# A change to a kernel

A Trainium2 kernel in raw Bass. Each change is traced through the code before it is run; then its result is given, and at the end why.

## The inputs

From the reference program:

~~~python
D_MODEL = 1024
BATCH = 1
SEQ = 256
DEPTH = 1
D_MIX = D_MODEL
MLA_HEADS = 8
MLA_NOPE = 64
MLA_ROPE = 32
MLA_V = 64
MLA_Q_RANK = 384
MLA_KV_RANK = 256
ROPE_BASE = 10000.0
MOBA_HEADS = 8
MOBA_HEAD_DIM = 64
MOBA_BLOCK = 256
MOBA_TOPK = 3
Q_BLOCK = 128
D_FF = 2816
FFN_RES = 0.5
EPS = 1e-6
NEG_INF = -1e30
IN_SPLITS = (MLA_Q_RANK, MLA_KV_RANK, MLA_ROPE,
             MOBA_HEADS * MOBA_HEAD_DIM, MOBA_HEADS * MOBA_HEAD_DIM, MOBA_HEADS * MOBA_HEAD_DIM)
D_IN = sum(IN_SPLITS)
D_CAT = MLA_HEADS * MLA_V + MOBA_HEADS * MOBA_HEAD_DIM
DEPTH_2 = 2
CHUNK = 64
N_MIXERS = 4
NORM_EPS = 1e-6
PLE_DIM = 256
SSD_D_INNER = 2 * D_MODEL
SSD_HEAD_DIM = 64
SSD_HEADS = SSD_D_INNER // SSD_HEAD_DIM
SSD_GROUPS = 4
SSD_HEADS_PER_GROUP = SSD_HEADS // SSD_GROUPS
SSD_STATE = 128
SSD_CONV = 4
SSD_CONV_DIM = SSD_D_INNER + 2 * SSD_GROUPS * SSD_STATE
SSD_IN_DIM = SSD_D_INNER + SSD_CONV_DIM + SSD_HEADS
RET_HEADS = 4
RET_QK_DIM = D_MODEL // RET_HEADS
DIFF_HEADS = 8
def setup_inputs(seed=0):
    out = dict(first_inputs(seed))
    for name, value in second_inputs(seed + 1).items():
        if name != "x":
            out[name + "_2"] = value
    return out
def setup_inputs(seed=0):
    import zlib
    import numpy as np
    out = dict(_drawn_inputs(seed))
    spreads = {}
    factors = {'ffn1_norm': 4.05,
     'mix_norm': 4.4,
     'mla_q_norm': 8.0,
     'mla_kv_norm': 8.0,
     'ffn2_norm': 5.013,
     'ffn_norm_2': 5.385,
     'ple_norm_2': 5.606,
     'ret_norm_2': 3.23}
    for name, (base, spread) in spreads.items():
        noise = np.random.default_rng([zlib.crc32(name.encode()), seed]).standard_normal(out[name].shape)
        drawn = base * np.exp(spread * noise) if base else spread * noise
        out[name] = __import__('jax').numpy.asarray(drawn.astype(out[name].dtype))
    for name, factor in factors.items():
        out[name] = (out[name] * factor).astype(out[name].dtype)
    return out
~~~

## The kernel

This version passes the check below. Parts that the changes do not touch are left out, as marked.

~~~python
from contextlib import ExitStack
import numpy as np
import concourse.bass as bass
from concourse import mybir
ALU = mybir.AluOpType
ACT = mybir.ActivationFunctionType
AX_X = mybir.AxisListType.X
F32 = mybir.dt.float32
F32R = mybir.dt.float32r
I32 = mybir.dt.int32
U32 = mybir.dt.uint32
P = 128
S = 256
NT = S // P
D = 1024
KD = D // P
# ... lines 17 to 19 left out
BANK = 512
FF = 2816
PAIRS = FF // (2 * P)
UNIT = 2048
RING = 4
HIGHS = 3
# ... lines 26 to 29 left out
LATENT = Q_RANK + KV_RANK + ROPE
# ... lines 31 to 41 left out
GROUP = DI // SSD_GROUPS
# ... lines 43 to 45 left out
for head in range(SSD_HEADS):
    if step < SSD_GROUPS * KD and head - 1 not in Z_DONE_AT:
        Z_STEP_OF_HEAD[head] = step
        step += 1
        if step % KD == 0:
            Z_DONE_AT[head] = step // KD - 1
assert step == SSD_GROUPS * KD
# ... lines 53 to 60 left out
EARLY_ROWS = 8
HEAD_AT = {3: 4, 4: 20, 5: 36, 6: 52, 7: 68}
HEAD_SLOTS = KD
PROJ_AT, PROJ_SLOTS = 92, 8
PAIRS_APART = 5
C_ID, C_TRI, C_STRI = 0, 128, 256
C_MASK = 384
C_MASKT = C_MASK + TRI
C_INV = C_MASKT + TRI
C_IOTA = C_INV + HALF
C_EPS = C_IOTA + TOPK
C_END = C_EPS + 1
R_DECAY = 0
R_COS = R_DECAY + RET_HEADS * TRI
R_SIN = R_COS + S
R_END = R_SIN + S
V_QN, V_KVN, V_DTB, V_ALOG, V_SKIP, V_END = 0, 384, 640, 672, 704, 736
(N_FFN1, N_MIX, N_FFN2, N_FINAL1, N_SSD, N_PEER0, N_PLE0, N_RET, N_PEER1, N_PLE1, N_FINAL) = range(11)
# ... lines 79 to 85 stand in the diff
TILE_BANKS = {N_PLE0: ((0, 1), (2, 3)), N_RET: ((4, 6), (5, 7)), N_PLE1: ((0, 1), (2, 3))}
HALF_KD = KD // 2
ADD_AT = PEER_HEADS * TOPK + 3
SQUARE_AT, SCALE_AT, TURN_AT, HIGH_AT = ADD_AT + 4, ADD_AT + 8, ADD_AT + 11, ADD_AT + 12
LOW_AT = HIGH_AT + HALF_KD
H_OF = {N_MIX: 1, N_FFN2: 2, N_FINAL1: 3, N_PEER0: 4, N_PLE0: 5, N_RET: 6, N_PEER1: 7, N_PLE1: 8, N_FINAL: 9}
U_FFN = 3 * PAIRS
U_MIX = 3 + 4 + 2 + 2 + 1 + 4
U_SSD = 1 + CONV_PAIRS + 8 + 8
U_PEER = 1 + 8
U_PLE = 4 + 1
U_RET = 8 + 8 + 8 + 8
A_FFN1 = 0
A_MIX = A_FFN1 + U_FFN
A_FFN2 = A_MIX + U_MIX
A_SSD = A_FFN2 + U_FFN
A_PEER0 = A_SSD + U_SSD
# ... lines 103 to 109 left out
SPLIT_NO = {u: i for i, u in enumerate(SPLIT_UNITS)}
# ... lines 111 to 138 left out
def build(nc, x, pos_row, pos_col, consts_d, ret_consts_d, vecs_d, gains_d, gain_cols_d, wide_d, units_d, conv_d, pt_d, uv0, uv1, out):
    with ExitStack() as ctx:
        def sb(name, shape, dt=F32):
            return ctx.enter_context(nc.sbuf_tensor(name, shape, dt))
        def sem(name):
            return ctx.enter_context(nc.semaphore(name))
# ... lines 145 to 151 left out
        xT = (sb("xT_hi", [P, KD, S], F32R),
              sb("xT_lo", [P, KD, S], F32R))
        lw, w_lo = twins("lw", [P, RING, UNIT])
        w_hi = sb("w_hi", [P, HIGHS, UNIT], F32R)
        gain = sb("gain", [P, 2, D])
        gain_col = sb("gain_col", [P, len(T_OF), KD])
        warm = sb("warm", [P, N_FINAL + 3])
# ... lines 159 to 193 left out
        def parts(offsets, name, *dims):
            return [region(offsets, f"{name}_{part}", *dims, place=arena_rounded) for part in ("hi", "lo")]
# ... lines 196 to 297 left out
        sel_i = sb("sel_i", [P, 2, TOPK])
        neg_top = sb("neg_top", [P, 1])
        exps = sb("exps", [P, TOPK])
        exp_sum = sb("exp_sum", [P, 1])
        exp_inv = sb("exp_inv", [P, 1])
        expert = [sb(f"expert{i}", [P, TOPK], U32) for i in range(2)]
        weight = [sb(f"weight{i}", [P, TOPK]) for i in range(2)]
        hid = [sb(f"hid{i}", [P, TOPK]) for i in range(2)]
        act_h = [sb(f"act_h{i}", [P, TOPK]) for i in range(2)]
        x_loaded = [sem(f"x_loaded{i}") for i in range(NT)]
        gain_col_loaded = sem("gain_col_loaded")
        consts_loaded = sem("consts_loaded")
        vecs_loaded = sem("vecs_loaded")
        pos_loaded = sem("pos_loaded")
        conv_loaded = sem("conv_loaded")
        pt_loaded = sem("pt_loaded")
        gain_loaded = [sem(f"gain_loaded{i}") for i in range(2)]
# ... lines 315 to 320 stand in the diff
        stored = sem("stored")
        dve_order = sem("dve_order")
        act_order = sem("act_order")
        h_ready = sem("h_ready")
        squared = sem("squared")
        root_ready = sem("root_ready")
        normed = sem("normed")
        turned = sem("turned")
        tile_turned = sem("tile_turned")
        tile_act = sem("tile_act")
        tile_dve = sem("tile_dve")
        first_tile = sem("first_tile")
        gate_first = sem("gate_first")
        xT_act = sem("xT_act")
        xT_dve = sem("xT_dve")
        silu_done = sem("silu_done")
        h_product = sem("h_product")
# ... lines 338 to 432 left out
        pT_low = sem("pT_low")
        def seg_of(i):
            return bank[i // 2 % 2][:, i % 2 * S:(i % 2 + 1) * S]
        block = ctx.enter_context(nc.Block())
        def wait_h(eng, n, t):
            if n == N_FFN1:
                eng.wait_ge(x_loaded[t], 16)
            elif n == N_SSD:
                eng.wait_ge(normed, 2 * N_FINAL1 + t + 1)
            else:
                eng.wait_ge(h_ready, 2 * (H_OF[n] - 1) + t + 1)
        def wait_gain(eng, n):
            eng.wait_ge(gain_loaded[ROW_OF[n] % 2], 16 * (ROW_OF[n] // 2 + 1))
        @block.sync
        def _(sp):
            def load_unit(u, slot, stored=0):
                sp.dma_start(lw[:, slot, :], units_d[u + stored]).then_inc(lw_loaded[slot], 16)
# ... lines 450 to 455 stand in the diff
                with sp.Fori(0, turns) as i:
                    for u in range(first, first + RING):
                        sp.wait_ge(lw_used, RING * i + (u - RING + 1))
                        load_unit(RING * i + u, u % RING, stored)
                for u in range(first + turns * RING, end):
                    sp.wait_ge(lw_used, u - RING + 1)
                    load_unit(u, u % RING, stored)
            loaded = RING
            for layer, first in enumerate((A_PLE0 + 1, A_PLE1 + 1)):
                if layer == 1:
                    load_units(loaded, A_RET)
                    load_units(A_RET, A_RET + 8, 8)
                    load_units(A_RET + 8, A_RET + 16, -8)
                    loaded = A_RET + 16
                load_units(loaded, first)
                sp.wait_ge(row_landed[SLOTS - 2], 16 * (layer + 1) * (ROWS * TOPK // SLOTS))
                loaded = first
            load_units(loaded, UNITS)
            for t in range(NT):
                sp.wait_ge(normed, 2 * N_FINAL + t + 1)
                sp.dma_start(out[t * P:(t + 1) * P], xn[:, t, :]).then_inc(stored, 16)
            sp.wait_ge(stored, NT * 16)
# ... lines 478 to 521 left out
            for j in range(1, peeled + 1):
                body(j, 0)
            with eng.Fori(0, (PAIRS - 1) // 4) as i:
                for e in range(4):
                    body(peeled + 1 + e, i)
        @block.scalar
        def _(act):
            n_act = [0]
            def link(ins):
                n_act[0] += 1
                ins.then_inc(act_order, 1)
                act.wait_ge(act_order, n_act[0])
            def copy(o, i):
                return nc.scalar.activation(o, i, ACT.Copy)
            units_split = [0]
            def high_part(u, i=0):
                no = SPLIT_NO[u]
# ... lines 539 to 544 stand in the diff
                    if u not in WHOLE:
                        high_part(u)
                units_split[0] = max(units_split[0], min(last, UNITS))
            def multiplied(n, ahead=AHEAD):
                split(n + ahead)
                act.wait_ge(lw_used, n)
            def load_gain(n):
                act.dma_start(gain[:, ROW_OF[n] % 2, :], gains_d[ROW_OF[n]].partition_broadcast(P)).then_inc(gain_loaded[ROW_OF[n] % 2], 16)
            def square_root_table(i):
# ... lines 554 to 559 stand in the diff
                for t in range(NT):
                    wait_h(act, n, t)
                    nc.scalar.activation(xn[:, t, :], h[:, t, :], ACT.Square, accum_out=ss[:, t:t + 1]).then_inc(squared, 1)
                    act.wait_ge(squared, NT * n + t + 1)
                    nc.scalar.activation(rt[:, t:t + 1], ss[:, t:t + 1], ACT.Sqrt, bias=eps, scale=1.0 / D).then_inc(root_ready, 1)
                split(ahead)
                if n == N_FFN1:
                    act.wait_ge(gain_col_loaded, 16)
                if n in T_OF:
                    for b in range(4):
                        act.wait_ge(turned, 4 * WHOLE_NO[n] + b + 1)
                        for e in range(2):
                            k = 2 * b + e
                            ins = nc.scalar.activation(xT[0][:, k, :], bank[TURN_BANK + b][:, e * S:(e + 1) * S], ACT.Identity,
                                                       scale=gain_col[:, T_OF[n], k:k + 1])
                        ins.then_inc(xT_act, 1)
            def sigmoid_table(i):
                nc.scalar.activation(warm[:, i:i + 1], ident[:, 0:1], ACT.Sigmoid)
            def root_tile(n, t):
# ... lines 579 to 581 left out
                nc.scalar.activation(rt[:, t:t + 1], ss[:, t:t + 1], ACT.Sqrt, bias=eps, scale=1.0 / D).then_inc(root_ready, 1)
            def high_tile(n, t, ks=range(KD)):
                for k in ks:
                    half, at = k // HALF_KD, k % HALF_KD
                    if at == 0:
                        act.wait_ge(tile_turned, 2 * TILE_NO[n, t] + half + 1)
                    ins = nc.scalar.activation(xT[0][:, k, t * P:(t + 1) * P], bank[TILE_BANKS[n][t][half]][:, at * P:(at + 1) * P],
# ... lines 589 to 591 left out
            def ffn(f):
                first = (A_FFN1, A_FFN2)[f]
                def silu(j, i=0):
                    act.wait_ge(lw_used, i * 12 + (first + (3 * j + 1 if j else 2)))
                    for ft in range(2):
                        nc.scalar.activation(sg[:, j % 2, ft, :], bank[2 * (j % 2) + ft][:, 0:S], ACT.Silu).then_inc(silu_done, 1)
# ... lines 598 to 614 left out
            def attention():
                multiplied(A_MIX + 3)
                copy(u1[:, 0, 0:LATENT // 2], bank[0][:, 0:LATENT // 2])
                copy(u1[:, 0, LATENT // 2:], bank[1][:, 0:LATENT // 2]).then_inc(latent_act, 1)
                for i in range(0, 4, 2):
                    multiplied(A_MIX + 3 + i + 1)
                    copy(mqkT[:, 2 * i:2 * i + 2, :], bank[4 + i][:, :].rearrange("p (k s) -> p k s", s=S)).then_inc(mqk_act, 1)
# ... lines 622 to 631 left out
                nc.scalar.activation(lrt[:, :, :], lms[:, :, :], ACT.Sqrt).then_inc(lat_root, 1)
                multiplied(A_MIX + 9)
                for t in range(NT):
                    copy(mv[:, t, :], bank[t][:, :]).then_inc(mv_act, 1)
                for i, n in enumerate((2, 2, 1)):
                    act.wait_ge(cT_done, i + 1)
                    copy(cT[0][:, 2 * i:2 * i + n, :], bank[2 + i][:, 0:n * S].rearrange("p (k s) -> p k s", s=S)).then_inc(cT_act, 1)
                multiplied(A_MIX + 11)
                for t in range(NT):
                    for c in range(2):
                        copy(q[:, t, 4 * c:4 * c + 4, :], bank[(5, 6, 7, 2)[2 * t + c]][:, 0:4 * QK].rearrange("p (h c) -> p h c", c=QK)).then_inc(q_act, 1)
                multiplied(A_MIX + 12)
                for t in range(NT):
                    for c in range(2):
                        src = bank[(0, 1, 3, 4)[2 * t + c]][:, :].rearrange("p (h c) -> p h c", c=NOPE + VD)
                        copy(kf[:, t, 4 * c:4 * c + 4, 0:NOPE], src[:, :, 0:NOPE]).then_inc(kv_act, 1)
                        copy(vv[:, t, 4 * c:4 * c + 4, :], src[:, :, NOPE:]).then_inc(kv_act, 1)
                for i in range(0, 8, 2):
                    act.wait_ge(qkT_done, i + 1)
                    dst = (qT, kT)[i // 4]
                    copy(dst[0:QK, 2 * (i % 4):2 * (i % 4) + 2, :], bank[i][0:QK, :].rearrange("p (h s) -> p h s", s=S)).then_inc(qkT_act, 1)
# ... lines 653 to 661 left out
                def probT_copy(g):
# ... lines 663 to 665 left out
                    copy(probT[:, g % SOFT_RING, :], bank[2 + g % 2][:, 0:TRI]).then_inc(pT_ready, 1)
# ... lines 667 to 672 left out
                for b in range(4):
                    act.wait_ge(catT_done, b + 1)
                    copy(xT[0][:, 2 * b:2 * b + 2, :], bank[b][:, :].rearrange("p (k s) -> p k s", s=S)).then_inc(catT_act, 1)
                split(A_FFN2 + AHEAD)
            def group_root(m, g):
                act.wait_ge(grp_mean, 4 * m + g + 1)
                nc.scalar.activation(grt[:, :, g:g + 1], gms[:, :, g:g + 1], ACT.Sqrt).then_inc(grp_root, 1)
            def group_turn(m):
                dst = (yT, roT)[m]
                for i in range(8):
                    act.wait_ge(yT_done, 8 * m + i + 1)
                    copy(dst[0][:, 2 * i:2 * i + 2, :], bank[TURN_BANKS[m][i]][:, :].rearrange("p (k s) -> p k s", s=S)).then_inc(yT_act, 1)
# ... lines 685 to 687 left out
            def ssd():
# ... lines 689 to 691 left out
                copy(dt_turned[0:SSD_HEADS, :], bank[6][0:SSD_HEADS, 0:S]).then_inc(dt_moved, 1)
# ... lines 693 to 715 left out
                def xs_copy(i):
                    act.wait_ge(xs_done, i + 1)
                    copy(xs[:, :, 2 * P * i:2 * P * (i + 1)], bank[4 + i % 2][:, :].rearrange("p (t n) -> p t n", t=NT)).then_inc(xs_ready, 1)
# ... lines 719 to 728 left out
                for g in range(SSD_GROUPS):
                    act.wait_ge(cb_done, g + 1)
                    copy(cb[:, g, :], bank[2 + g][:, 0:TRI]).then_inc(cb_ready, 1)
# ... lines 732 to 738 left out
                def gate(c):
                    act.wait_ge(lw_used, A_SSD + 1 + CONV_PAIRS + 2 * (c + 1))
                    for t in range(NT):
                        copy(z[:, t, c * BANK:(c + 1) * BANK], bank[6 + t][:, :]).then_inc(z_ready, 1)
                def silu(c):
                    act.wait_ge(z_ready, NT * (c + 1))
                    for t in range(NT):
                        part = z[:, t, c * BANK:(c + 1) * BANK]
                        nc.scalar.activation(part, part, ACT.Silu).then_inc(z_gated, 1)
# ... lines 748 to 774 left out
            def retention():
                for c in range(4):
                    multiplied(A_RET + 2 * (c + 1))
                    copy(rv[:, 0, c * BANK:(c + 1) * BANK], bank[4 + 2 * (c % 2)][:, :]).then_inc(rv_act, 1)
# ... lines 779 to 801 left out
            def peer_keys(layer):
# ... lines 803 to 805 left out
                copy(wide[:, :], lw[:, first % RING, :]).then_inc(lw_used, 1)
                act.dma_start(pt_whole, pt_d[:, layer]).then_inc(pt_loaded, 16)
            def peer(layer):
                first = (A_PEER0, A_PEER1)[layer]
                def queries(i):
# ... lines 811 to 813 left out
                    copy(pqT[:, i % 2], bank[4 + i % 2][:, :].rearrange("p (k s) -> p k s", s=S)).then_inc(pq_act, 1)
                def scores(i):
                    act.wait_ge(score_done, 8 * layer + i + 1)
                    src = bank[6 + i % 2][:, :].rearrange("p (t k) -> p t k", t=NT)
                    for t in ((slice(0, NT),) if i < 7 else (slice(0, 1), slice(1, 2))):
                        dst = score[:, 0:ROWS, :].rearrange("p (t r) k -> p t r k", t=NT)[:, t, i, :]
                        copy(dst, src[:, t, :]).then_inc(score_act, 1)
# ... lines 821 to 830 left out
                def beside(slot):
# ... lines 832 to 838 left out
                    if slot == PROJ_AT - 8:
                        split((A_PLE0, A_PLE1)[layer] + 1)
                        act.wait_ge(pt_loaded, 16 * (layer + 1))
                        copy(pT[0], pt_whole).then_inc(pT_high, 1)
                    if slot == SQUARE_AT:
                        root_tile((N_PLE0, N_PLE1)[layer], 0)
                    if HIGH_AT <= slot < HIGH_AT + KD:
# ... lines 846 to 856 left out
            def ple(layer):
# ... lines 858 to 884 left out
                if layer == 0:
                    high_tile(N_RET, 0, range(HALF_KD))
                    split(A_RET + 2)
                    high_tile(N_RET, 0, range(HALF_KD, KD))
# ... lines 889 to 896 left out
            norm(N_FFN1, A_FFN1 + 1)
# ... lines 898 to 902 left out
            load_gain(N_PEER0)
            ffn(0)
            norm(N_MIX)
            attention()
            norm(N_FFN2)
            ffn(1)
            norm(N_FINAL1)
            norm(N_SSD)
            load_gain(N_PEER1)
            ssd()
            norm(N_PEER0)
            peer_keys(0)
            peer(0)
            load_gain(N_FINAL)
            ple(0)
            retention()
            norm(N_PEER1)
            peer_keys(1)
            peer(1)
            ple(1)
        @block.vector
        def _(dve):
            n_dve = [0]
            V = nc.vector
            def link(ins):
                n_dve[0] += 1
# ... lines 929 to 936 stand in the diff
            def split(last):
                for u in range(units_split[0], min(last, UNITS)):
                    if u not in WHOLE:
                        low_part(u)
                units_split[0] = max(units_split[0], min(last, UNITS))
            def multiplied(n):
                split(n + AHEAD)
                dve.wait_ge(lw_used, n)
            def low_of(parts, ks, src):
                return V.tensor_tensor(parts[1][:, ks, :], src.rearrange("p (k s) -> p k s", s=S), parts[0][:, ks, :].bitcast(F32),
                                       ALU.subtract)
            def norm(n, ahead=0):
                for t in range(NT):
                    dve.wait_ge(root_ready, NT * n + t + 1)
                    link(V.reciprocal(rs[:, t:t + 1], rt[:, t:t + 1]))
                    if n in T_OF:
                        V.tensor_scalar(xn[:, t, :], h[:, t, :], rs[:, t:t + 1], None, ALU.mult).then_inc(normed, 1)
                    else:
                        dst = h if n == N_FINAL1 else xn
                        if t == 0:
# ... lines 957 to 967 stand in the diff
                            ins = V.scalar_tensor_tensor(xT[1][:, k, :], bank[TURN_BANK + b][:, e * S:(e + 1) * S], gain_col[:, T_OF[n], k:k + 1],
                                                         xT[0][:, k, :].bitcast(F32), ALU.mult, ALU.subtract)
                        ins.then_inc(xT_dve, 1)
            def scale_tile(n, t):
                dve.wait_ge(root_ready, NT * n + t + 1)
                link(V.reciprocal(rs[:, t:t + 1], rt[:, t:t + 1]))
                if n == N_FINAL:
                    if t == 0:
                        wait_gain(dve, n)
                    V.scalar_tensor_tensor(xn[:, t, :], h[:, t, :], rs[:, t:t + 1], gain[:, ROW_OF[n] % 2, :],
                                           ALU.mult, ALU.mult).then_inc(normed, 1)
                else:
                    V.tensor_scalar(xn[:, t, :], h[:, t, :], rs[:, t:t + 1], None, ALU.mult).then_inc(normed, 1)
            def low_tile(n, t, ks=range(KD)):
                for k in ks:
                    half, at = k // HALF_KD, k % HALF_KD
                    if at == 0:
                        dve.wait_ge(tile_act, 2 * TILE_NO[n, t] + half + 1)
                    ins = V.scalar_tensor_tensor(xT[1][:, k, t * P:(t + 1) * P], bank[TILE_BANKS[n][t][half]][:, at * P:(at + 1) * P],
                                                 gain_col[:, T_OF[n], k:k + 1], xT[0][:, k, t * P:(t + 1) * P].bitcast(F32),
                                                 ALU.mult, ALU.subtract)
# ... lines 989 to 993 left out
            def add_to_h(sources, scale=None, last=True):
                for i, (b, t, c) in enumerate(sources):
                    part = h[:, t, c:c + BANK]
                    if scale is None:
                        ins = V.tensor_tensor(part, bank[b][:, :], part, ALU.add)
                    else:
                        ins = V.scalar_tensor_tensor(part, bank[b][:, :], scale, part, ALU.mult, ALU.add)
# ... lines 1001 to 1008 left out
            def ffn(f):
                first = (A_FFN1, A_FFN2)[f]
                def hidden(j, i=0):
                    pairs = PAIRS * f + j
                    for ft in range(2):
                        dve.wait_ge(silu_done, i * 8 + (2 * pairs + ft + 1))
                        if ft == 0 and pairs:
                            dve.wait_ge(hT_ready, i * 4 + pairs)
                        V.tensor_tensor(h_full[:, ft, :], sg[:, j % 2, ft, :], bank[2 * (j % 2) + ft][:, S:2 * S],
# ... lines 1018 to 1021 left out
                    V.tensor_tensor(hT[1][:, j % 2], h_full[:, :, :], hT[0][:, j % 2].bitcast(F32), ALU.subtract).then_inc(hT_ready, 1)
# ... lines 1023 to 1036 left out
            def positions():
# ... lines 1038 to 1045 left out
                for t, a, n in spans:
                    link(V.tensor_scalar(far[:, a:a + n], pos_hi[:, 0:n], pos_hi[:, S + t:S + t + 1], 65536.0, ALU.subtract, ALU.mult))
                    link(V.scalar_tensor_tensor(dist[:, a:a + n], pos_lo[:, 0:n], pos_lo[:, S + t:S + t + 1], far[:, a:a + n],
                                                ALU.subtract, ALU.add))
# ... lines 1050 to 1055 left out
                for part in parts + (float(2 * np.pi - sum(parts)),):
                    link(V.scalar_tensor_tensor(ang[:, :, :], turns[:, :, :], -part, ang[:, :, :], ALU.mult, ALU.add))
# ... lines 1058 to 1061 left out
            def rope(x1, x2, shape):
# ... lines 1063 to 1073 left out
                V.tensor_tensor(x1, tmp[0], tmp[1], ALU.subtract)
                return V.tensor_tensor(x2, tmp[2], tmp[3], ALU.add)
            def attention():
# ... lines 1077 to 1093 left out
                for i, n in enumerate((2, 2, 1)):
                    dve.wait_ge(cT_act, i + 1)
                    low_of(cT, slice(2 * i, 2 * i + n), bank[2 + i][:, 0:n * S]).then_inc(cT_dve, 1)
# ... lines 1097 to 1108 left out
                def normalise(m):
                    heads = slice(m * HEADS, (m + 1) * HEADS)
# ... lines 1111 to 1138 left out
                for b in range(4):
                    dve.wait_ge(catT_act, b + 1)
                    low_of(xT, slice(2 * b, 2 * b + 2), bank[b][:, :]).then_inc(catT_dve, 1)
# ... lines 1142 to 1148 left out
            def group_norm(m, g, src, gate):
# ... lines 1150 to 1153 left out
                for t in range(NT):
                    part = src[:, t, g * GROUP:(g + 1) * GROUP]
                    ins = V.scalar_tensor_tensor(part, part, grs[:, t, g:g + 1], wide[:, g * GROUP:(g + 1) * GROUP], ALU.mult, ALU.mult)
                    if gate is not None:
                        link(ins)
                        ins = V.tensor_tensor(part, part, gate[:, t, g * GROUP:(g + 1) * GROUP], ALU.mult)
                    ins.then_inc(grp_ready, 1)
            def group_out(m, src, gate=None):
                dst = (yT, roT)[m]
                def low(g):
                    for i in (2 * g, 2 * g + 1):
                        dve.wait_ge(yT_act, 8 * m + i + 1)
                        low_of(dst, slice(2 * i, 2 * i + 2), bank[TURN_BANKS[m][i]][:, :]).then_inc(yT_dve, 1)
# ... lines 1167 to 1180 left out
            def ssd():
# ... lines 1182 to 1191 left out
                link(V.scalar_tensor_tensor(rest, one, -1.0, e, ALU.add, ALU.subtract))
# ... lines 1193 to 1195 left out
                link(V.tensor_tensor(rest, log, rest, ALU.subtract))
                link(V.scalar_tensor_tensor(dt, raw, 0.0, rest, ALU.max, ALU.add))
                V.scalar_tensor_tensor(a, dt, -1.0, ssd_a[:, :].unsqueeze(1).to_broadcast([P, NT, SSD_HEADS]), ALU.mult, ALU.mult).then_inc(a_ready, 1)
                def cums():
# ... lines 1200 to 1202 left out
                    both, low = slice(0, 2 * SSD_HEADS), slice(SSD_HEADS, 2 * SSD_HEADS)
                    link(V.tensor_copy(cumT[both], bank[7][both, P:P + S]))
                    V.tensor_tensor(cumT[low], bank[7][low, P:P + S], cumT[low].bitcast(F32), ALU.subtract).then_inc(cum_ready, 1)
# ... lines 1206 to 1234 left out
                def carry(g):
                    part = slice(g * GROUP, (g + 1) * GROUP)
                    heads = slice(g * HEADS_OF_GROUP, (g + 1) * HEADS_OF_GROUP)
                    dve.wait_ge(carry_done, g + 1)
                    dve.wait_ge(skip_ready, NT)
                    link(V.tensor_tensor(by_head(carried[:, part]), by_head(bank[2 + g][:, :]),
                                         from_start[:, heads].unsqueeze(2).to_broadcast([P, HEADS_OF_GROUP, SSD_P]), ALU.mult))
                    V.tensor_tensor(y[:, 1, part], y[:, 1, part], carried[:, part], ALU.add).then_inc(carry_added, 1)
                def gate_y(g, tiles=range(NT)):
# ... lines 1244 to 1247 left out
                    for t in tiles:
                        part = y[:, t, g * GROUP:(g + 1) * GROUP]
                        link(V.tensor_tensor(part, bank[2 + 2 * (g % 2) + t][:, :], part, ALU.add))
                        V.tensor_tensor(part, part, z[:, t, g * GROUP:(g + 1) * GROUP], ALU.mult).then_inc(y_gated, 1)
# ... lines 1252 to 1272 left out
            def retention():
# ... lines 1274 to 1277 left out
                for i in range(8):
# ... lines 1279 to 1284 left out
                    V.tensor_tensor(dst[:, 2 * (i % 4), :], by_cos[:, 0, :], by_sin[:, 1, :], ALU.subtract)
# ... lines 1286 to 1304 left out
            def peer(layer):
# ... lines 1306 to 1312 left out
                def sums(of, n):
                    half = n // EARLY_ROWS
                    shape = [P, half, n, EARLY_ROWS]
                    return V.tensor_tensor(of[:, 0:n * n].rearrange("p (c a b) -> p c a b", c=half, a=n),
                                           top_v[:, 0, 0:n].unsqueeze(1).unsqueeze(3).to_broadcast(shape),
                                           top_v[:, 1, 0:n].rearrange("p (c b) -> p c b", c=half).unsqueeze(2).to_broadcast(shape), ALU.add)
# ... lines 1319 to 1321 left out
                def first_pick():
                    flat = [cand[:, i].rearrange("p a b -> p (a b)") for i in range(2)]
                    whole, early, late = slice(0, TOPK), slice(0, EARLY_ROWS), slice(EARLY_ROWS, TOPK)
# ... lines 1325 to 1434 left out
                row_gain((N_PEER0, N_PEER1)[layer], 0)
                weigh(0, 0)
                def beside(slot):
# ... lines 1438 to 1442 left out
                    if slot == PROJ_AT - 5:
                        dve.wait_ge(pT_high, layer + 1)
                        V.tensor_tensor(pT[1], pt_whole, pT[0].bitcast(F32), ALU.subtract).then_inc(pT_low, 1)
                    if slot == PROJ_AT + PROJ_SLOTS + 4:
                        row_gain((N_PEER0, N_PEER1)[layer], 1)
# ... lines 1448 to 1451 left out
                    if LOW_AT <= slot < LOW_AT + KD:
# ... lines 1453 to 1456 left out
                def two_rows(first, i, slots):
                    tile = first // PEER_HEADS
                    for par in range(2):
                        row = first + par
                        ahead = pick(i * 2 + (row + 1), 1 - par)
# ... lines 1462 to 1464 left out
                        for k in range(TOPK):
# ... lines 1466 to 1471 left out
                            n = next(ahead, None)
                            if k >= 1:
# ... lines 1474 to 1476 left out
                                n = next(ahead, None)
# ... lines 1478 to 1484 left out
            def ple(layer):
                n, first = (N_PLE0, N_PLE1)[layer], (A_PLE0, A_PLE1)[layer] + 1
                def gated(c, t):
                    part = slice(c * BANK, (c + 1) * BANK)
                    dve.wait_ge(pg_ready, 4 * layer + 2 * c + t + 1)
                    link(V.tensor_tensor(ple_mul[:, t, part], bank[4 + 2 * c + t][:, :], ple_gate[:, t, part], ALU.mult))
                    ins = V.tensor_tensor(h[:, t, part], h[:, t, part], ple_mul[:, t, part], ALU.add)
                    if c == 1:
                        ins.then_inc(h_ready, 1)
                split(first + 1)
                scale_tile(n, 1)
                split(first + 2)
                low_tile(n, 1)
                split(first + 3)
                gated(0, 0)
                split(first + 4)
                gated(0, 1)
                gated(1, 0)
                split(A_RET + 1 if layer == 0 else UNITS)
                scale_tile((N_RET, N_FINAL)[layer], 0)
                gated(1, 1)
                if layer == 0:
                    low_tile(N_RET, 0, range(HALF_KD))
                    split(A_RET + 2)
                    low_tile(N_RET, 0, range(HALF_KD, KD))
                    scale_tile(N_RET, 1)
# ... lines 1511 to 1516 stand in the diff
            attention()
            norm(N_FFN2)
            ffn(1)
            norm(N_FINAL1)
            norm(N_SSD)
            ssd()
            norm(N_PEER0)
            peer(0)
            ple(0)
            retention()
            norm(N_PEER1)
            peer(1)
            ple(1)
        @block.tensor
        def _(pe):
            unit = [0]
            def mm(o, lhsT, rhs, start, stop, **more):
                return nc.tensor.matmul(o, lhsT, rhs, start=start, stop=stop, **more)
            arriving = [None]
            def next_unit(u=None, i=0):
                if u is None:
                    while unit[0] in WHOLE:
                        unit[0] += 1
# ... lines 1540 to 1546 stand in the diff
                mm(o, lhsT[0], rhs[1], False, False, **more)
                return mm(o, lhsT[1], rhs[0], False, stop, **more)
            def arrived(k):
                if arriving[0] and k % 2 == 0:
                    pe.wait_ge(arriving[0][0], arriving[0][1] + k // 2 + 1)
            def both(parts, *at):
                return [a[at] for a in parts]
            def stay_busy(b, products):
                for _ in range(products):
                    mm(bank[b][:, 0:S], zeros, consts[:, 0:S], True, True)
# ... lines 1557 to 1562 stand in the diff
                            ins = nc.tensor.transpose(bank[TURN_BANK + b][:, k * S + t * P:k * S + (t + 1) * P],
                                                      xn[:, t, (2 * b + k) * P:(2 * b + k + 1) * P], ident)
                        if t == 1:
                            ins.then_inc(turned, 1)
                arriving[0] = (xT_dve, 4 * WHOLE_NO[n])
            def turn_tile(n, t):
                pe.wait_ge(normed, NT * n + t + 1)
                for half in range(2):
                    for at in range(HALF_KD):
                        k = half * HALF_KD + at
                        ins = nc.tensor.transpose(bank[TILE_BANKS[n][t][half]][:, at * P:(at + 1) * P], xn[:, t, k * P:(k + 1) * P], ident)
                    ins.then_inc(tile_turned, 1)
            ALL = slice(None)
            def turned_pair(*pair, **more):
                for _ in turned_steps(*pair, **more):
                    pass
            def turned_steps(outs, src, u=None, i=0, units_left=None):
                w = [a.rearrange("p (k n) -> p k n", k=KD) for a in next_unit(u, i)]
                for e in range(2):
                    if e == 1 and units_left is not None:
                        pe.wait_ge(lw_used, units_left)
                    for k in range(KD):
                        if e == 0:
                            arrived(k)
                        ins = product(outs[e], both(w, ALL, k, slice(e * P, (e + 1) * P)), both(src, ALL, k, ALL), k == 0, k == KD - 1)
                        if (e, k) == (1, KD - 1):
# ... lines 1589 to 1596 left out
            def row_steps(outs, src, kts, width, by_tile=False):
                K, at_k = sum(kts), 0
                for n in kts:
                    w = [a[:, 0:n * width].rearrange("p (k n) -> p k n", n=width) for a in next_unit()]
                    if by_tile and at_k + n == K:
                        for o, t, a, b in outs:
                            for k in range(n):
                                if t == 0:
                                    arrived(at_k + k)
                                ins = product(o, both(src, ALL, at_k + k, slice(t * P, (t + 1) * P)), both(w, ALL, k, slice(a, b)),
# ... lines 1607 to 1610 left out
                    for k in range(n):
                        arrived(at_k + k)
                        for o, t, a, b in outs:
                            ins = product(o, both(src, ALL, at_k + k, slice(t * P, (t + 1) * P)), both(w, ALL, k, slice(a, b)),
# ... lines 1615 to 1620 left out
            def rows_by_tile(n, outs, first_done, turn_at=None):
                w = []
                for t in range(NT):
                    for k in range(KD):
                        half, at = k // HALF_KD, k % HALF_KD
                        if (t, k) == (0, turn_at):
                            turn_tile(n, 1)
                        if at == 0:
                            pe.wait_ge(tile_dve, 2 * TILE_NO[n, t] + half + 1)
                            if t == 0:
                                w.append([a.rearrange("p (k n) -> p k n", n=BANK) for a in next_unit()])
                        ins = product(outs[t], both(xT, ALL, k, slice(t * P, (t + 1) * P)), both(w[half], ALL, at, ALL), k == 0, k == KD - 1)
                        if t == 0 and k == KD - 1 and first_done:
                            ins.then_inc(first_done, 1)
                        if t == 1 and at == HALF_KD - 1:
                            ins.then_inc(lw_used, 1)
            def ffn(f):
                first = (A_FFN1, A_FFN2)[f]
                def gate_up(u, j, i=0):
                    for g in range(2):
                        w = [a.rearrange("p (k n) -> p k n", k=KD) for a in next_unit(u + g, i)]
                        for ft in range(2):
# ... lines 1643 to 1648 stand in the diff
                        ins.then_inc(lw_used, 1)
                def down(u, j, i=0):
                    w = [a.rearrange("p (e n) -> p e n", e=2) for a in next_unit(u, i)]
                    pe.wait_ge(hT_ready, i * 4 + (PAIRS * f + j + 1))
                    for t, ft in ([(t, ft) for ft in range(2) for t in range(NT)] if j < PAIRS - 1 else
                                  [(t, ft) for t in range(NT) for ft in range(2)]):
                        for c in range(2):
                            ins = product(bank[4 + 2 * t + c][:, :], both(hT, ALL, j % 2, ft, slice(t * P, (t + 1) * P)),
                                          both(w, ALL, ft, slice(c * BANK, (c + 1) * BANK)), j == 0 and ft == 0, True, skip_group_check=True)
                        if j == PAIRS - 1 and (t, ft) == (0, 1):
                            ins.then_inc(first_tile, 1)
                    ins.then_inc(lw_used, 1)
                def body(j, i):
                    u = first + 3 * j - 1
                    gate_up(u, j, i)
                    down(u + 2, j - 1, i)
# ... lines 1665 to 1668 left out
            def attention():
                half = LATENT // 2
                rows([(bank[2 * t + c][:, 0:half], t, c * half, (c + 1) * half) for t in range(NT) for c in range(2)],
# ... lines 1672 to 1688 left out
                rows([(bank[(5, 6, 7, 2)[2 * t + c]][:, 0:4 * QK], t, c * 4 * QK, (c + 1) * 4 * QK) for t in range(NT) for c in range(2)],
                     both(cT, ALL, slice(0, 3)), (2, 1), HEADS * QK)
                pe.wait_ge(mv_act, 2)
                rows([(bank[(0, 1, 3, 4)[2 * t + c]][:, :], t, c * BANK, (c + 1) * BANK) for t in range(NT) for c in range(2)],
                     both(cT, ALL, slice(3, 5)), (2,), D)
# ... lines 1694 to 1747 left out
            def group_out(m, src, srcT):
# ... lines 1749 to 1758 left out
                if m == 0:
                    pe.wait_ge(e_ready, SSD_HEADS)
                    stay_busy(0, 8)
# ... lines 1762 to 1774 left out
            def ssd():
                def steps():
                    w = [a[:, 0:KD * SSD_HEADS].rearrange("p (k n) -> p k n", k=KD) for a in next_unit()]
                    for k in range(KD):
                        ins = product(bank[6][0:SSD_HEADS, 0:S], both(w, ALL, k, ALL), both(xT, ALL, k, ALL), k == 0, k == KD - 1)
# ... lines 1780 to 1785 left out
                def cums():
# ... lines 1787 to 1791 left out
                    for t in range(NT):
                        for copy in range(2):
                            ins = mm(bank[7][copy * SSD_HEADS:(copy + 1) * SSD_HEADS, (t + 1) * P:(t + 2) * P], a[:, t, :], tri, True, True)
# ... lines 1795 to 1865 left out
            def retention():
                turn_tile(N_RET, 0)
                for c in range(4):
# ... lines 1869 to 1872 left out
                    if c == 0:
                        rows_by_tile(N_RET, out, None, turn_at=KD - 2)
# ... lines 1875 to 1916 left out
            def peer(layer):
# ... lines 1918 to 1929 left out
                def projection():
# ... lines 1931 to 1933 left out
                    for c in range(2):
                        for t in range(NT):
                            for k in range(2):
                                ins = product(bank[4 + 2 * c + t][:, :], both(pT, ALL, k, slice(t * P, (t + 1) * P)),
                                              both(w, ALL, k, slice(c * BANK, (c + 1) * BANK)), k == 0, k == 1)
# ... lines 1939 to 1969 left out
            def ple(n):
                pe.wait_ge(tile_dve, 2 * TILE_NO[n, 0] + 2)
                stay_busy(0, 6)
# ... lines 1973 to 1975 left out
            norm(N_FFN1)
            ffn(0)
            norm(N_MIX)
            attention()
            norm(N_FFN2)
            ffn(1)
            norm(N_SSD)
            ssd()
            peer_start(N_PEER0)
            norm(N_PEER0)
# ... lines 1986 to 1988 left out
            peer_start(N_PEER1)
            norm(N_PEER1)
            peer(1)
            ple(N_PLE1)
def blocks(w, first, last, step, kts):
    k_tiles = np.asarray(w).reshape(-1, P, w.shape[-1])
    for a in range(first, last, step):
        k = 0
        for n in kts:
            part = k_tiles[k:k + n, :, a:a + step].transpose(1, 0, 2).reshape(P, -1)
            yield np.pad(part, ((0, 0), (0, UNIT - part.shape[1])))
            k += n
def kernel(**inputs):
# ... lines 2002 to 2007 left out
    def peer_units(layer):
        units.append(v["peer_keys_2"][layer].transpose(3, 0, 1, 2).reshape(P, -1))
        add(v["peer_w_q_2"][layer], 0, 2 * PEER_HEADS * KEYS, 2 * P, (KD,))
# ... lines 2011 to 2013 left out
    def ffn_units(n):
        gate, up, down = (v[f"ffn{n}_w_{g}"][0] for g in ("gate", "up", "down"))
        for j in range(PAIRS + 1):
            if j < PAIRS:
                add(gate[:, 2 * P * j:2 * P * (j + 1)], 0, 2 * P, 2 * P, (KD,))
                add(up[:, 2 * P * j:2 * P * (j + 1)], 0, 2 * P, 2 * P, (KD,))
# ... lines 2020 to 2024 left out
    add(w_in, LATENT, LATENT + 2 * MOBA, 2 * P, (KD,))
# ... lines 2026 to 2030 left out
    add(ssd_in, DI, DI + 2 * P, 2 * P, (KD,))
    add(ssd_in, DI + CONV_DIM, DI + CONV_DIM + SSD_HEADS, SSD_HEADS, (KD,))
    add(ssd_in, DI + 2 * P, DI + CONV_DIM, 2 * P, (KD,))
# ... lines 2034 to 2037 left out
    add(ret_in, 0, 2 * D, 2 * P, (KD,))
# ... lines 2039 to 2045 left out
    arrays = {
# ... lines 2047 to 2053 left out
        "gain_cols": np.stack([v["ffn1_norm"][0], v["mix_norm"][0], v["ffn2_norm"][0], mix[0], ffn[0], ple[0],
                               mix[1], ffn[1], ple[1]]).reshape(-1, KD, P).transpose(2, 0, 1),
# ... lines 2056 to 2069 left out
~~~

## The check

Each version is built for the chip and then run in the instruction-level simulator with its race detector on. The run must end, and the outputs must be finite and agree with the reference within bounds. A version can fail by a data race, a semaphore race, a deadlock, NaN or inf, wrong values, a read of memory that it has not written, or a refusal by the build. The simulator fills memory that was never written with NaN and refuses most reads of bytes that still belong to an earlier tile.

## Change 1, to the kernel above

~~~diff
--- before.py
+++ after.py
@@ -79,7 +79,7 @@
 T_OF = {n: i for i, n in enumerate((N_FFN1, N_MIX, N_FFN2, N_SSD, N_PEER0, N_PLE0, N_RET, N_PEER1, N_PLE1))}
 ROW_OF = {n: i for i, n in enumerate((N_FINAL1, N_PEER0, N_PEER1, N_FINAL))}
 (E_FFN1, E_MIX, E_FFN2, E_SSD, E_RET) = range(5)
-BUSY_BEFORE = {N_FFN1: 0, N_MIX: 3, N_FFN2: 3, N_SSD: 10, N_PEER0: 0, N_PEER1: 0}
+BUSY_BEFORE = {N_FFN1: 6, N_MIX: 3, N_FFN2: 3, N_SSD: 10, N_PEER0: 0, N_PEER1: 0}
 WHOLE_NO = {n: i for i, n in enumerate(BUSY_BEFORE)}
 TURN_BANK = 4
 TILE_NO = {(n, t): NT * i + t for i, n in enumerate((N_PLE0, N_RET, N_PLE1)) for t in range(NT)}
@@ -315,6 +315,9 @@
         wide_loaded = sem("wide_loaded")
         lw_loaded = [sem(f"lw_loaded{i}") for i in range(RING)]
         lw_used = sem("lw_used")
+        warm_set = sem("warm_set")
+        first_hi = sem("first_hi")
+        first_lo = sem("first_lo")
         hi_ready = sem("hi_ready")
         lo_ready = sem("lo_ready")
         ret_loaded = sem("ret_loaded")
@@ -450,6 +453,8 @@
             for t in range(NT):
                 sp.dma_start(h[:, t, :], x[t * P:(t + 1) * P]).then_inc(x_loaded[t], 16)
             for u in range(RING):
+                if u == 1:
+                    sp.wait_ge(x_loaded[NT - 1], 16)
                 load_unit(u, u)
             def load_units(first, end, stored=0):
                 turns = (end - first) // RING
@@ -539,6 +544,11 @@
                 act.wait_ge(lw_loaded[u % RING], i * (12 // RING * 16) + 16 * (u // RING + 1))
                 if no >= HIGHS:
                     act.wait_ge(lw_used, i * 12 + (SPLIT_UNITS[no - HIGHS] + 1))
+                if u == A_FFN1 and i == 0:
+                    half = UNIT // 2
+                    copy(w_hi[:, 0, 0:half], lw[:, 0, 0:half]).then_inc(first_hi, 1)
+                    copy(w_hi[:, 0, half:], lw[:, 0, half:]).then_inc(hi_ready, 1)
+                    return
                 copy(w_hi[:, no % HIGHS, :], lw[:, u % RING, :]).then_inc(hi_ready, 1)
             def split(last):
                 for u in range(units_split[0], min(last, UNITS)):
@@ -554,6 +564,8 @@
                 nc.scalar.activation(warm[:, i:i + 1], ident[:, 0:1], ACT.Sqrt)
             def norm(n, ahead=0):
                 if n == N_FFN1:
+                    act.wait_ge(warm_set, 1)
+                    nc.scalar.activation(warm[:, 0:1], warm[:, 1:2], ACT.Sqrt)
                     act.wait_ge(consts_loaded, 16)
                 else:
                     square_root_table(n)
@@ -929,8 +941,16 @@
                 ins.then_inc(dve_order, 1)
                 dve.wait_ge(dve_order, n_dve[0])
             units_split = [0]
+            def first_low(half):
+                dve.wait_ge((first_hi, hi_ready)[half], 1)
+                part = slice(half * (UNIT // 2), (half + 1) * (UNIT // 2))
+                V.tensor_tensor(w_lo[:, 0, part], lw[:, 0, part], w_hi[:, 0, part].bitcast(F32),
+                                ALU.subtract).then_inc((first_lo, lo_ready)[half], 1)
             def low_part(u, i=0):
                 no = SPLIT_NO[u]
+                if u == A_FFN1 and i == 0:
+                    first_low(1)
+                    return
                 dve.wait_ge(hi_ready, i * 12 + (no + 1))
                 V.tensor_tensor(w_lo[:, u % RING, :], lw[:, u % RING, :], w_hi[:, no % HIGHS, :].bitcast(F32),
                                 ALU.subtract).then_inc(lo_ready, 1)
@@ -957,11 +977,15 @@
                             wait_gain(dve, n)
                         V.scalar_tensor_tensor(dst[:, t, :], h[:, t, :], rs[:, t:t + 1], gain[:, ROW_OF[n] % 2, :],
                                                ALU.mult, ALU.mult).then_inc(normed, 1)
-                split(ahead)
+                if n != N_FFN1:
+                    split(ahead)
                 if n in T_OF:
                     if n == N_FFN1:
+                        first_low(0)
                         dve.wait_ge(gain_col_loaded, 16)
                     for b in range(4):
+                        if n == N_FFN1 and b == 2:
+                            split(ahead)
                         dve.wait_ge(xT_act, 4 * WHOLE_NO[n] + b + 1)
                         for e in range(2):
                             k = 2 * b + e
@@ -1511,6 +1535,7 @@
                     low_tile(N_RET, 1)
                 else:
                     scale_tile(N_FINAL, 1)
+            V.memset(warm[:, :], 1.0).then_inc(warm_set, 1)
             norm(N_FFN1, A_FFN1 + 1)
             ffn(0)
             norm(N_MIX)
@@ -1540,7 +1565,10 @@
                     u = unit[0]
                     unit[0] += 1
                 no = SPLIT_NO[u]
-                pe.wait_ge(lo_ready, i * 12 + (no + 1))
+                if u == A_FFN1 and i == 0:
+                    pe.wait_ge(first_lo, 1)
+                else:
+                    pe.wait_ge(lo_ready, i * 12 + (no + 1))
                 return w_hi[:, no % HIGHS, :], w_lo[:, u % RING, :]
             def product(o, lhsT, rhs, start, stop, **more):
                 mm(o, lhsT[0], rhs[0], start, False, **more)
@@ -1557,6 +1585,8 @@
             def norm(n):
                 stay_busy(2 if n in (N_PEER0, N_PEER1) else 0, BUSY_BEFORE[n])
                 for t in range(NT):
+                    if t == 1 and n == N_FFN1:
+                        stay_busy(0, 2)
                     pe.wait_ge(normed, 2 * n + t + 1)
                     for b in range(4):
                         for k in range(2):
@@ -1643,6 +1673,8 @@
                             for k in range(KD):
                                 if ft == 0:
                                     arrived(k)
+                                if (u, j, g, ft, k) == (A_FFN1, 0, 0, 0, KD // 2):
+                                    pe.wait_ge(lo_ready, 1)
                                 ins = product(bank[2 * (j % 2) + ft][:, g * S:(g + 1) * S], both(w, ALL, k, slice(ft * P, (ft + 1) * P)),
                                               both(xT, ALL, k, ALL), k == 0, k == KD - 1)
                         arriving[0] = None
~~~

### Trace

1. The hunks in order.
- `BUSY_BEFORE[N_FFN1]` goes from 0 to 6: six PE products into `bank[0][:, 0:S]`, reading `zeros` and `consts`.
- Three new semaphores: `warm_set`, `first_hi`, `first_lo`.
- SP waits for `x_loaded[NT - 1]` before it loads unit 1.
- ACT `high_part` splits unit 0 into two copies, incrementing `first_hi`, then `hi_ready`.
- ACT `norm(N_FFN1)` waits `warm_set`, then does a Sqrt from `warm[:, 1:2]` to `warm[:, 0:1]`.
- DVE gains `first_low(half)`; `low_part` of unit 0 does half 1 only.
- DVE `norm(N_FFN1)` does half 0 before the turned banks and half 1 at `b == 2`.
- DVE starts with `V.memset(warm[:, :], 1.0)`.
- PE `next_unit` of unit 0 waits `first_lo`; `norm` adds two products before tile 1; `gate_up` waits `lo_ready` at k = 4.

2. SP: can the new wait stop the queue? Both x loads are issued ahead of it, each increments its own `x_loaded[t]` by 16, and unit 0 is issued before `u == 1`. The Trainium skill's DMA page says that the full 16 means all data landed, and nothing of SP's own later work is needed for x to land. Units 1 to 3 keep their slots and counts. No cycle.

3. `warm`: is column 1 written before ACT reads it? DVE's first main-program instruction is the memset of all columns, with `.then_inc(warm_set, 1)`; ACT does `act.wait_ge(warm_set, 1)` first. The read is column 1 and the write column 0, both [P, 1]. Printed table warmers in later norms write `warm[:, n]`, n >= 1, on ACT after that wait, so they follow the memset. DVE waits for nothing before the memset, so there is no cycle. The Sqrt has no bias operand, as `grt` shows is an accepted form. ACT may read SBUF and write SBUF. Closed.

4. ACT unit 0: `split(1)` runs u = 0. `next_unit`'s `no + 1` counts and `no >= HIGHS` with HIGHS = 3 give slot 0 with no reuse wait, provided unit 0 is split number 0, which the fixed `w_hi[:, 0, ...]` assumes; the `SPLIT_UNITS` definition is left out, but the first gate unit is the lowest unit. After `lw_loaded[0] >= 16`, columns 0:1024 go to `w_hi[:, 0]` with `first_hi` = 1, and 1024:2048 with `hi_ready` = 1. The total of `hi_ready` per unit stays one, so unit 1 still brings it to 2.

5. DVE unit 0: `first_low(0)` waits `first_hi >= 1`, reads `lw[:, 0, 0:1024]` and `w_hi` of the same columns, writes the same columns of `w_lo` and raises `first_lo` to 1. Later `split(1)` reaches `low_part(0)`, then `first_low(1)`: wait `hi_ready >= 1`, columns 1024:2048, `lo_ready` = 1. Is any half done twice or never? `if n != N_FFN1: split(ahead)` skips the old place, and the `b == 2` place sets `units_split[0]` to 1, so each half is done once. Inputs all start at partition 0, so the quadrant warning of the Trainium skill's VectorE page is not met.

6. Does the DVE order make a cycle? At b = 0 and 1 it waits `xT_act >= 1` and `>= 2`. ACT runs `split(1)` before its own b loop, so both halves of the high part precede `xT_act`. ACT's b loop waits `turned`, which PE raises after `normed` = 2, and DVE raised that before `first_low(0)`. At b = 2 the wait on `hi_ready` is for an ACT copy that preceded `xT_act` 1. No edge goes back.

7. PE reads of unit 0. `gate_up(u, j, i)` at j = 0 rearranges 2048 columns as 8 k of 256, so k = 0..3 is columns 0:1024, exactly half 0.
- Trip (g, ft, k) = (0, 0, 0): `first_lo >= 1` covers `w_lo` and, through `first_hi`, `w_hi`.
- k = 3: column 1023 at most, covered.
- k = 4: `arrived(4)` waits `xT_dve >= 3`, then `pe.wait_ge(lo_ready, 1)` covers 1024:2048 before the product.
- ft = 1, all k: later on the same queue, covered.
- g = 1: `next_unit(1)` waits `lo_ready >= 2`, unit 1's own.
DVE's half 1 precedes its b = 2 work, so the k = 4 wait does not deadlock.

8. Reuse. `lw` slot 0 is refilled after `lw_used >= 1`, incremented by PE's last product of unit 0, which followed both low halves. `w_hi` slot 0 is rewritten for split 3 after `lw_used >= 1`. `w_lo` slot 0 is rewritten for unit 4, whose high part waited on later unit use. All ordered. Could the special case fire again? In the rolled loops u is a Python number above 0, so `u == A_FFN1` is false before i is compared. Closed.

9. The PE fillers' output. Bank 0 columns 0:256 are written with start and stop True, before any reader. The transposes of `norm` use banks 4 to 7, and bank 0 is first read by `silu` after `lw_used`. `gate_up`'s k = 0 product starts a new group in the same columns, on the same engine, and the Trainium skill's PSUM page says PE's writes land in issue order. No conflict.

10. The fillers' inputs. The two at t = 1 follow `normed >= 1`, which follows `root_ready`, which follows `act.wait_ge(consts_loaded, 16)`; so `consts` has landed. The six at t = 0 precede the `normed` wait in `norm`. Who orders them after the loading of `consts` and the writing of `zeros`? No printed PE line does, and the printed DVE main program writes no `zeros` ahead of `norm`. The definition of `zeros`, its writer, and lines 1973 to 1975 just before PE's `norm(N_FFN1)` are left out. A start wait on PE could stand there; neither its presence nor its absence can be settled. If it is missing, the first product races with the load or the fill of its operands.

11. Space and semaphores: no new buffers. Three semaphores are added; the total cannot be formed from the printed lines.

12. Weighing. The split handshake of unit 0, the riskiest new access, is closed at k = 4 by `pe.wait_ge(lo_ready, 1)` and at k = 0 by `pe.wait_ge(first_lo, 1)`. The `warm` read is closed by `warm_set`. The one open place is the six early fillers, whose deciding lines are unprinted; a fault there would be a data race on `consts` or `zeros`. Nothing printed shows a failure, so a pass is the forecast, held with limited confidence.

Verdict before the run: it passes the check (chance of passing: 60 in 100).

### Result

The version passed the check. It also gave the right result on a Trainium2 chip.

## Why change 1 passed

A near version deadlocked:

~~~text
DeadlockException: Deadlock detected!
simulate(): machine quiescent with 43 timeline(s) still parked — deadlock:
  core 0 I-1117: parked on SemWait { wait: SyncWait { sync_type: semaphore, id: 116, ant_name: Some("warm_set"), wait_mode: sem_ge_imm, wait_value: Some(1), wait_reg: None }, receive_overhead_ns: 8 }
  core 0 I-16396: parked on SemWait { wait: SyncWait { sync_type: semaphore, id: 115, ant_name: Some("lw_used"), wait_mode: sem_ge_reg, wait_value: None, wait_reg: Some("SP_tmp_66") }, receive_overhead_ns: 0 }
[cut]
~~~

From that version to this one (the hunks that bear on the fault; 6 others are left out):

~~~diff
--- before.py
+++ after.py
@@ -1524,4 +1536,5 @@
                 else:
                     scale_tile(N_FINAL, 1)
+            V.memset(warm[:, :], 1.0).then_inc(warm_set, 1)
             norm(N_FFN1, A_FFN1 + 1)
             ffn(0)
~~~

The easiest place to break is the new first wait on ACT, `act.wait_ge(warm_set, 1)`. It stands ahead of the Sqrt from `warm[:, 1:2]` and of everything `norm(N_FFN1)` does on ACT. One printed line meets it: `V.memset(warm[:, :], 1.0).then_inc(warm_set, 1)`, which opens the DVE program before any DVE wait. It also writes the column that the Sqrt reads.

The near version lacked this memset. Its message shows I-1117 parked on `warm_set` at value 1, likely ACT's wait. The other printed entry, on `lw_used` with register `SP_tmp_66`, is likely a consequence: SP waits for PE to use units, and PE waits for work behind ACT. The deciding rule, from code and message: a wait on a semaphore that nothing increments never ends.

The unit-0 split holds too. `pe.wait_ge(first_lo, 1)` covers k = 0 to 3, columns 0:1024. At k = 4 `pe.wait_ge(lo_ready, 1)` covers the rest. ACT makes both high halves before it raises `xT_act`, so DVE's half 1 at `b == 2` closes no cycle. `lo_ready` still rises by one for unit 0.

The trace in hindsight. The forecast was right. Step 3 decided it: it paired the `warm_set` wait with the memset that raises it and that fills column 1. Steps 5 to 7 closed the split of unit 0, and their counts recompute: `arrived(4)` waits for `xT_dve` 3, and half 0 is columns 0:1024. Step 4 rested partly on the left-out definition of `SPLIT_UNITS`. Step 10 left open what orders the six early products behind the writers of `zeros` and `consts`; the race detector reported nothing, so the simulator finds that order present, likely in left-out lines.

To carry over. When a change puts a wait on a new semaphore at the head of an engine's program, find the instruction that increments it and check that its engine reaches it without needing the waiting engine.
